# A change to a kernel

A Trainium2 kernel in Tile. Each change is traced through the code before it is run; then its result is given, and at the end why.

## The inputs

From the reference program:

~~~python
D_MODEL = 1024
BATCH = 1
SEQ = 1024
DEPTH = 1
GRID_W = 64
CTX_LEN = 256
D_BRANCH = D_MODEL // 2
NA_HEAD_DIM = 64
NA_HEADS = D_BRANCH // NA_HEAD_DIM
WIN_ROWS = 8
WIN_COLS = 16
Q_COLS = 16
BAND_COLS = min(Q_COLS + WIN_COLS, GRID_W)
SHORT_CONV_W = 3
CONF_CONV_W = 31
N_BRANCH = 3
EPS = 1e-6
NEG_INF = -1e30
A_Q = 0 * D_BRANCH
A_K = 1 * D_BRANCH
A_V = 2 * D_BRANCH
A_Z = 3 * D_BRANCH
B_B = 4 * D_BRANCH
B_C = 5 * D_BRANCH
B_V = 6 * D_BRANCH
B_Z = 7 * D_BRANCH
C_GLU = 8 * D_BRANCH
C_Z = 10 * D_BRANCH
GATES = 11 * D_BRANCH
D_IN = GATES + N_BRANCH * D_MODEL
kernel_name = 'hybrid_na_shortconv_conformer_dit'
_drawn_inputs = setup_inputs
def setup_inputs(seed: int = 0) -> dict:
    key = jax.random.key(seed)
    ks = jax.random.split(key, 20)
    def nrm(k, shape, scale):
        return jax.random.normal(k, shape, jnp.float32) * scale
    return {
        'x': nrm(ks[0], (BATCH, SEQ, D_MODEL), 1.0),
        'c': nrm(ks[1], (BATCH, D_MODEL), 1.0),
        'ctx': nrm(ks[2], (BATCH, CTX_LEN, D_MODEL), 1.0),
        'c_ctx': nrm(ks[3], (D_MODEL,), 1.0),
        'norm_g': 1.0 + nrm(ks[4], (DEPTH, D_MODEL), 0.05),
        'w_ada': nrm(ks[5], (DEPTH, D_MODEL, 3 * D_MODEL), D_MODEL ** -0.5),
        'b_ada': nrm(ks[6], (DEPTH, 3 * D_MODEL), 0.02),
        'w_in': nrm(ks[7], (DEPTH, D_MODEL, D_IN), D_MODEL ** -0.5),
        'q_norm_g': 1.0 + nrm(ks[8], (DEPTH, NA_HEAD_DIM), 0.05),
        'k_norm_g': 1.0 + nrm(ks[9], (DEPTH, NA_HEAD_DIM), 0.05),
        'rpb': nrm(ks[10], (DEPTH, NA_HEADS, 2 * WIN_ROWS - 1, 2 * WIN_COLS - 1), 0.1),
        'conv_short_w': nrm(ks[11], (DEPTH, SHORT_CONV_W, D_BRANCH), SHORT_CONV_W ** -0.5),
        'conv_conf_w': nrm(ks[12], (DEPTH, CONF_CONV_W, D_BRANCH), CONF_CONV_W ** -0.5),
        'conv_conf_b': nrm(ks[13], (DEPTH, D_BRANCH), 0.02),
        'ln_conf_g': 1.0 + nrm(ks[14], (DEPTH, D_BRANCH), 0.05),
        'ln_conf_b': nrm(ks[15], (DEPTH, D_BRANCH), 0.02),
        'w_out_a': nrm(ks[16], (DEPTH, D_BRANCH, D_MODEL), D_BRANCH ** -0.5),
        'w_out_b': nrm(ks[17], (DEPTH, D_BRANCH, D_MODEL), D_BRANCH ** -0.5),
        'w_out_c': nrm(ks[18], (DEPTH, D_BRANCH, D_MODEL), D_BRANCH ** -0.5),
        'w_o': nrm(ks[19], (DEPTH, D_MODEL, D_MODEL), D_MODEL ** -0.5),
    }
def setup_inputs(seed=0):
    import zlib
    import numpy as np
    out = dict(_drawn_inputs(seed))
    spreads = {}
    factors = {'ctx': 3.369,
     'q_norm_g': 8.0,
     'k_norm_g': 8.0,
     'rpb': 49.503,
     'conv_conf_b': 8.0,
     'ln_conf_g': 7.172,
     'ln_conf_b': 27.228}
    for name, (base, spread) in spreads.items():
        noise = np.random.default_rng([zlib.crc32(name.encode()), seed]).standard_normal(out[name].shape)
        drawn = base * np.exp(spread * noise) if base else spread * noise
        out[name] = __import__('jax').numpy.asarray(drawn.astype(out[name].dtype))
    for name, factor in factors.items():
        out[name] = (out[name] * factor).astype(out[name].dtype)
    return out
~~~

## The kernel

This version passes the check below. Parts that the changes do not touch are left out, as marked.

~~~python
from contextlib import ExitStack
import concourse.bass as bass
import concourse.tile as tile
from concourse import mybir
from concourse._compat import with_exitstack
from concourse.masks import make_identity
F32 = mybir.dt.float32
F32R = mybir.dt.float32r
BF16 = mybir.dt.bfloat16
AF = mybir.ActivationFunctionType
ALU = mybir.AluOpType
AX = mybir.AxisListType
PSUM = bass.MemoryType.PSUM
DRAM = bass.MemoryType.DRAM
P = 128
D = 1024
KT = 8
S = 1024
L = 256
EPS = 1e-6
HD = 64
IMG_W = 48
TYPE_OFF = (0, 288, 672)
MASK_N = 960
MASK_PAD = 1024
WARM = 10
NT = 2
ROWS = 14
LAG = 3
EARLY = 6
RAW1 = 6
CTX_AT = (8, 3, 3, 3)
LO_POOL, LO_POOL2, W_POOL = (7,), (4, 5, 6, 7), (0, 1, 2, 4, 5, 6)
CTX_ROWS = {0: 1, 1: 2, 2: 3, 3: 4, 4: 5, 5: 6, 6: 7, 7: 7}
@with_exitstack
def tile_hybrid(ctx: ExitStack, tc, x, xT, cx, cond, crow, ng, w_ada, b_ada, wqkv, wz,
# ... lines 37 to 39 left out
    cst = ctx.enter_context(tc.tile_pool(name="cst", bufs=1))
    hctx = ExitStack()
    hp_pool = hctx.enter_context(tc.tile_pool(name="hT", bufs=1))
    edge = ctx.enter_context(tc.tile_pool(name="edge", bufs=1, side="right"))
    edge.tile([P, 32], F32, name="edge")
    rp = ctx.enter_context(tc.tile_pool(name="rp", bufs=6, side="right"))
    wctx = ExitStack()
    wp = wctx.enter_context(tc.tile_pool(name="w", bufs=9, side="right"))
    dram = ctx.enter_context(tc.tile_pool(name="dram", bufs=1, space=DRAM))
    mctx = ExitStack()
    ps_m = mctx.enter_context(tc.tile_pool(name="ps_m", bufs=2, space=PSUM))
    ps_q = mctx.enter_context(tc.tile_pool(name="ps_q", bufs=1, space=PSUM))
    cst.tile([P, 56], F32, name="pad0")
    ident = cst.tile([P, P], F32, name="ident")
    make_identity(nc, ident)
    ones = cst.tile([P, P], F32, name="ones")
    pool.memset(ones, 1.0)
    half_neg = cst.tile([P, 8], F32, name="half_neg")
    pool.memset(half_neg, -0.5)
    def const(src, shape, name):
        t = cst.tile(shape, F32, name=name)
        nc.sync.dma_start(t, src)
        return t
    def rsqrt_mean(dst, ss, n, k):
        pool.tensor_scalar(out=dst, in0=ss, scalar1=1.0 / n, scalar2=EPS, op0=ALU.mult, op1=ALU.add)
        pool.tensor_tensor(out=dst, in0=dst, in1=half_neg[:, :k], op=ALU.pow)
    def split_chunk(src, n, lo_eng, raw=None):
        wp = state["wp"]
        if raw is None:
            raw = wp.tile([P, 384], F32, tag="wr", name="wr", bufs=3)
            nc.sync.dma_start(raw[:, :n], src)
        hi = wp.tile([P, 384], F32R, tag="wh", name="wh")
        act.copy(hi[:, :n], raw[:, :n])
        lo = wp.tile([P, 384], F32R, tag="wl", name="wl")
        state["lo"] = lo_eng.tensor_tensor(out=lo[:, :n], in0=raw[:, :n], in1=hi[:, :n].bitcast(F32), op=ALU.subtract)
        return hi, lo
    def load_w(src, kts, lo_eng):
        parts = []
        for k0 in range(0, kts, 3):
            n = min(3, kts - k0)
            hi, lo = split_chunk(src[:, k0 * P : (k0 + n) * P], n * P, lo_eng)
            for i in range(n):
                parts.append((hi[:, i * P : (i + 1) * P], lo[:, i * P : (i + 1) * P]))
        return parts
    def mm3(ps, terms):
        n = len(terms)
        for i, (ah, al, bh, bl) in enumerate(terms):
            pe.matmul(ps, ah, bh, start=i == 0, stop=False)
            pe.matmul(ps, ah, bl, start=False, stop=False)
            pe.matmul(ps, al, bh, start=False, stop=i == n - 1)
    def qkv_weights(hp):
        return [split_chunk(wqkv[hp, :, k * 384 : (k + 1) * 384], 384, (dve, pool)[k % 2]) for k in range(KT)]
    vd = [dram.tile([S, P], F32, name=f"vd{i}") for i in range(4)]
    yad = [dram.tile([P, S], F32, name=f"yad{i}") for i in range(4)]
    ud = [dram.tile([P, S], F32, name=f"ud{i}") for i in range(4)]
    zad = [dram.tile([P, S], F32, name=f"zad{i}") for i in range(4)]
    zbd = [dram.tile([P, S], F32, name=f"zbd{i}") for i in range(4)]
    ysd = [[[dram.tile([P, S], F32, name=f"ysd{n}{i}{h}") for h in range(2)] for i in range(4)] for n in range(2)]
    zcd = [dram.tile([P, S], F32, name=f"zcd{i}") for i in range(4)]
    cvd = [dram.tile([P, S], F32, name=f"cvd{i}") for i in range(4)]
    gd = [dram.tile([P, S], F32, name=f"gd{i}") for i in range(3 * KT)]
    td = [[dram.tile([P, 512], F32, name=f"td{i}{j}") for j in range(4)] for i in range(4)]
    ZA, BG, CG, BV, BZ, CA, CGL, CZ, GT = 0, 4, 8, 12, 16, 20, 24, 28, 32
    B512 = [slice(0, 512), slice(512, 1024)]
    state = {"wp": wp}
    qg8 = cst.tile([P, 1], F32, name="qg8")
    kgn = cst.tile([P, 1], F32, name="kgn")
    def qkv(hp, w=None, cts=None, first=(), psc=None, mid=None):
        w = w or qkv_weights(hp)
        qT = a1.tile([P, S], F32, tag="qT", name="qT")
        kT = a1.tile([P, 8, P], F32, tag="kT", name="kT")
        kcT = a1.tile([P, L], F32, tag="kcT", name="kcT")
        tms = []
        def image(ts):
            for t in ts:
# ... lines 115 to 117 left out
                else:
                    ps = ps_m.tile([P, 512], F32, tag="m", name="ps")
                    mm3(ps[:, :384], [(hcols(0, k, sl), hcols(1, k, sl), w[k][0], w[k][1]) for k in range(KT)])
                tm = a1.tile([P, 256], F32, tag="tm", name="tm", bufs=5)
                raw = a1.tile([P, 384], F32, tag="raw", name="raw", bufs=3)
# ... lines 123 to 126 left out
                if t % 4 == 3:
                    hf = t // 4
                    ps = ps_q.tile([P, 512], F32, tag="q", name="psq")
# ... lines 130 to 133 left out
                    ps = ps_q.tile([P, 512], F32, tag="q", name="psk")
# ... lines 135 to 139 left out
        def values():
            vb = a1.tile([P, 8, P], F32, tag="vb", name="vb")
            vsrc = vd[hp].rearrange("(r j c) d -> j r c d", r=16, j=8, c=8)
            for j in range(8):
                nc.sync.dma_start(vb[:, j, :], vsrc[j])
            return vb
        def context():
            if not state["vc"]:
                a1.tile([P, 2 * L], F32R, tag="cht", name="cht", bufs=4)
            state["vc"] = 1
            vc = [a1.tile([P, 2, P], F32R, tag=f"vc{h}", name="vc") for h in range(2)]
            pc = psc or [ps_m.tile([P, 512], F32, tag="m", name="psc"), ps_q.tile([P, 512], F32, tag="q", name="psc")]
            for k in range(KT):
                if cts:
                    cht = cts[k // 2][:, k % 2]
                else:
                    cht = a1.tile([P, 2 * L], F32R, tag="cht", name="cht", bufs=4)
# ... lines 157 to 164 left out
            pst_ = ps_q.tile([P, 512], F32, tag="q", name="pskc")
            for t in range(2):
                tm = a1.tile([P, 256], F32, tag="tm", name="tmc", bufs=5)
                raw = a1.tile([P, 384], F32, tag="raw", name="rawc", bufs=3)
# ... lines 169 to 188 left out
        state[hp] = (qT, kT, kcT, vb, vc)
    def norm(ps, dst, n):
        sq = a1.tile([P, 256], F32, tag="sqh", name="sqh", bufs=1)
        act.activation(sq[:, : n * HD], ps, AF.Square)
        ss = cst.tile([P, 4], F32, tag="ssh", name="ssh", bufs=3)
        dve.tensor_reduce(out=ss[:, :n], in_=sq[:, : n * HD].rearrange("p (h d) -> p h d", d=HD), axis=AX.X, op=ALU.add)
        rsqrt_mean(ss[:, :n], ss[:, :n], HD, n)
        dve.tensor_tensor(out=dst.rearrange("p (h d) -> p h d", d=HD), in0=ps.rearrange("p (h d) -> p h d", d=HD),
                          in1=ss[:, :n].rearrange("p (h o) -> p h o", o=1).broadcast_to([P, n, HD]), op=ALU.mult)
    hlf = [[hp_pool.tile([P, 2, 512], F32R, name=f"ha{k}") for k in range(KT)]]
    def hcols(part, k, sl):
        o = sl.start // 512
        return hlf[o][k][:, part, sl.start - o * 512 : sl.stop - o * 512]
    chd = dram.tile([KT, P, 2 * L], F32, name="chd")
    def tmp(name="tmp"):
        return rp.tile([P, 512], F32, tag="tmp", name=name)
    a1ctx = ExitStack()
    a1 = a1ctx.enter_context(tc.tile_pool(name="a1", bufs=1))
    A_t = cst.tile([P, KT, 2], F32, name="A_t")
    state["vc"] = 0
    B_t = cst.tile([P, KT, 2], F32, name="B_t")
    def glu(i, load=None):
        for _ in glu_steps(i, load):
            pass
    def glu_steps(i, load=None):
# ... lines 214 to 216 left out
        for b in range(2):
            ps = ps_m.tile([P, 512], F32, tag="m", name="gps")
# ... lines 219 to 224 left out
        for b in range(2):
            ps = ps_m.tile([P, 512], F32, tag="m", name="aps")
# ... lines 227 to 229 left out
    with tc.tile_pool(name="st", bufs=1) as st, tc.tile_pool(name="ps_t", bufs=1, space=PSUM) as pst:
        zr = rp.tile([P, 512], F32R, tag="tmp", name="zr")
        dve.tensor_copy(zr, half_neg[:, 0:1].broadcast_to([P, 512]))
        warm = pst.tile([P, 512], F32, tag="t", name="warm", bufs=NT)
        for i in range(WARM):
            pe.matmul(warm, zr[:, :P], zr, start=True, stop=True)
        def row4k(name, dt=F32):
            return st.tile([P, D], dt, tag="row", name=name, bufs=ROWS)
        def four(t):
            return t.rearrange("p (a b n) -> p a b n", a=2, b=2)
        def two(t):
            return t.rearrange("p (a n) -> p a n", a=2)
        cond_t = const(cond, [P, KT, 2], "cond_t")
        sig = cst.tile([P, KT, 2], F32, name="sig")
        act.activation(sig, cond_t, AF.Sigmoid)
        dve.tensor_tensor(out=cond_t, in0=cond_t, in1=sig, op=ALU.mult)
        def silu_rows(i):
            r = row4k("sc1") if i else st.tile([P, D], F32, name="sc")
            for h in range(2):
                ps = pst.tile([P, 512], F32, tag="t", name="c_ps", bufs=NT)
                for k in range(4):
                    pe.transpose(out=ps[:, k * P : k * P + P], in_=cond_t[:, 4 * h + k, i : i + 1].broadcast_to([P, P]), identity=ident)
                if i:
                    act.copy(r[:, B512[h]], ps)
                else:
                    dve.tensor_copy(r[:, B512[h]], ps)
            return four(r)
        def load_w_ada(k):
            ws = []
            for j in (1, 0):
                w = four(hp_pool.tile([P, D], F32, tag=f"hb{7 - 2 * k - j}", name="wada") if 2 * k + j < EARLY else row4k("wada"))
                nc.sync.dma_start(w, four(w_ada[j, k]))
                ws.append(w)
            return ws
        def load_x(src, t, x_):
            nc.sync.dma_start(x_, four(src[t * P : (t + 1) * P, :]))
            return x_
        def normed(xt, eng=dve):
            sq = st.tile([P, 2, 2, 256], BF16, tag="sq", name="sq")
            ss = st.tile([P, 1], F32, tag="ss", name="ss", bufs=2)
            act.activation(sq, xt, AF.Square, accum_out=ss)
            rs = st.tile([P, 1], F32, tag="rs", name="rs", bufs=2)
            rsqrt_mean(rs, ss, D, 1)
            eng.tensor_scalar(out=xt, in0=xt, scalar1=rs, scalar2=None, op0=ALU.mult)
            return xt
        def modulated(k, tiles, i, hi, lo, on=act, sub=dve):
            n = len(tiles) * P
            pt = pst.tile([P, 512], F32, tag="t", name="xT_ps", bufs=NT)
# ... lines 278 to 281 left out
            xh = st.tile([P, 512], F32, tag="xh", name="xh", bufs=3)
# ... lines 283 to 290 left out
        b1 = cst.tile([P, KT], F32, name="b1")
        pool.tensor_scalar(out=b1, in0=b_t[:, 8:16], scalar1=1.0, scalar2=None, op0=ALU.add)
        x0 = [load_x(x, t, four(a1.tile([P, D], F32, tag=("qT", "kT", "vb")[t], name="xt")) if t < 3 else four(row4k("xt"))) for t in range(4)]
        wa = [load_w_ada(0)]
        scx = silu_rows(1)
        first = [ps_m.tile([P, 512], F32, tag="m", name="ps") for t in range(2)]
        first += [pst.tile([P, 512], F32, tag="k", name="ps", bufs=3) for t in range(3)]
        first.append(ps_q.tile([P, 512], F32, tag="q", name="ps"))
        dx = st.tile([P, KT, 2], F32, name="dx")
        w0 = []
        def image_ada(k):
            junk = st.tile([P, 2, 2, 256], BF16, tag="junk", name="junk", bufs=1)
            da = st.tile([P, 2], F32, tag="da", name="da", bufs=2)
            for j in range(2):
                dve.scalar_tensor_tensor(out=junk, in0=wa[k][j], scalar=1.0, in1=sc, op0=ALU.mult, op1=ALU.mult,
                                         accum_out=da[:, j : j + 1])
            dve.tensor_scalar(out=A_t[:, k, 0:1], in0=da[:, 0:1], scalar1=b1[:, k : k + 1], scalar2=ng_t[:, k : k + 1], op0=ALU.add, op1=ALU.mult)
            state["ada"] = dve.tensor_scalar(out=B_t[:, k, 0:1], in0=da[:, 1:2], scalar1=b_t[:, k : k + 1], scalar2=None, op0=ALU.add)
        def ctx_ada(i):
            k, j = i // 2, i % 2
            w, d = wa[k][j], dx[:, k, j : j + 1]
            if i not in CTX_ROWS:
                junk = st.tile([P, 2, 2, 256], BF16, tag="junk", name="junk", bufs=1)
                dve.scalar_tensor_tensor(out=junk, in0=w, scalar=1.0, in1=scx, op0=ALU.mult, op1=ALU.mult, accum_out=d)
            else:
                pool.tensor_tensor(out=w, in0=w, in1=scx, op=ALU.mult)
                sq = st.tile([P, 2, 2, 256], BF16, tag="sq", name="sq")
                act.activation(sq, w, AF.Identity, accum_out=d)
# ... lines 319 to 322 left out
        def outer(k, ts):
            for t in ts:
                o, sl = first[t][:, :384], slice(t * P, t * P + P)
                pe.matmul(o, hcols(0, k, sl), w0[k][0], start=k == 0, stop=False)
                pe.matmul(o, hcols(0, k, sl), w0[k][1], start=False, stop=False)
                pe.matmul(o, hcols(1, k, sl), w0[k][0], start=False, stop=k == KT - 1)
        hlf.append([])
        def second(k):
            hlf[1].append(hp_pool.tile([P, 2, 512], F32R, tag=f"hb{k}", name=f"hb{k}"))
            modulated(k, x1, 0, hcols(0, k, slice(512, 768)), hcols(1, k, slice(512, 768)), act, (dve, pool)[k in LO_POOL2])
            outer(k, (4, 5))
# ... lines 334 to 361 left out
        def rest_image():
            x1 = [normed(load_x(x, t, four(row4k("xt")))) for t in (6, 7)]
            for k in range(KT):
                modulated(k, x1, 0, hcols(0, k, slice(768, S)), hcols(1, k, slice(768, S)), (act, dve)[k % 4 > 0])
# ... lines 366 to 371 left out
        def load_rows(src):
            hi, lo = row4k("ghi", F32R), row4k("glo", F32R)
            for o in range(0, D, 384):
                sl = slice(o, min(o + 384, D))
                raw = wp.tile([P, 384], F32, tag="wr", name="wr", bufs=3)
                n = sl.stop - o
                nc.sync.dma_start(raw[:, :n], src[:, sl])
                act.copy(hi[:, sl], raw[:, :n])
                dve.tensor_tensor(out=lo[:, sl], in0=raw[:, :n], in1=hi[:, sl].bitcast(F32), op=ALU.subtract)
            return [(hi[:, k * P : k * P + P], lo[:, k * P : k * P + P]) for k in range(KT)]
        def context_h():
            for k in range(0, KT, 2):
                c = two(row4k("ch0", F32R))
                for i in range(2):
                    modulated(k + i, xc, 1, c[:, i, :L], c[:, i, L:], dve, pool)
                nc.sync.dma_start(chd[k : k + 2].rearrange("k p n -> p k n"), c.bitcast(F32))
                ch0.append(c)
        def middle():
            g = glu_steps(0, load_rows)
            for c in (0, 1, 0):
                context_h() if c else next(g, None)
# ... lines 393 to 397 left out
        qkv(0, w0, ch0, first, [pst.tile([P, 512], F32, tag="k", name="psc", bufs=3) for _ in range(2)], middle)
        w1 = [split_chunk(wqkv[1, :, k * 384 : k * 384 + 384], 384, (dve, pool)[k % 2], w1raw[k] if k < RAW1 else None)
              for k in range(KT)]
    with tc.tile_pool(name="at", bufs=1, reuse_waits="tile") as at, \
            tc.tile_pool(name="ps_s", bufs=1, space=PSUM) as ps_s, \
            tc.tile_pool(name="ps_p", bufs=2, space=PSUM) as ps_p:
        mk = []
        mka = at.tile([P, 2, MASK_PAD], BF16, name="mka")
# ... lines 406 to 414 left out
        for h in range(2):
            t = at.tile([P, S], F32R, name=f"qlz{h}")
# ... lines 417 to 419 left out
        for i in range(4):
            t = at.tile([P, 768], F32, name=f"pbuf{i}")
# ... lines 422 to 424 left out
        def stacks(hp, h):
# ... lines 426 to 428 left out
            qd = at.tile([P, S], F32R, tag=f"qd{h}", name="qd")
            ql = qlz[h]
            ks = at.tile([P, 8, P], F32R, tag=f"ks{h}", name="ks")
            kc = at.tile([P, L], F32R, tag=f"kc{h}", name="kc")
            vs = at.tile([P, 8, P], F32R, tag=f"vs{h}", name="vs")
# ... lines 434 to 443 left out
        def attend(hp):
            ya = at.tile([P, 16, 64], F32, tag="ya", name="ya", bufs=1)
            for h in range(2):
# ... lines 447 to 451 left out
                for hf in range(2):
                    v = at.tile([P, 12, IMG_W], F32, tag="vimg", name="vimg", bufs=2)
                    nc.sync.dma_start(v, rpbs[head, :, 4 - 4 * hf : 16 - 4 * hf])
                    vt.append(v)
                for cb in range(4):
# ... lines 457 to 461 left out
                    for hf in range(2):
                        bias = at.tile([P, 384], F32, tag="bias", name="bias", bufs=3)
# ... lines 464 to 467 left out
                        sl = ps_s.tile([P, 512], F32, tag="sl", name="sl")
                        sc = ps_s.tile([P, 512], F32, tag="sc", name="sc")
# ... lines 470 to 476 left out
                        mn = cst.tile([P, 4], F32, tag="mn", name="mn", bufs=4)
# ... lines 478 to 490 left out
                    py = ps_s.tile([P, 512], F32, tag="py", name="py")
                    for g in range(0, n + 2, 2):
                        m = min(2, n + 2 - g)
                        pp = ps_p.tile([P, 512], F32, tag="pp", name="pp")
# ... lines 495 to 499 left out
                        ph = at.tile([P, 512], F32R, tag="ph", name="ph", bufs=3)
                        act.copy(ph[:, : m * 256], pp[:, : m * 256])
                        plo = at.tile([P, 512], F32R, tag="plo", name="plo", bufs=3)
                        dve.tensor_tensor(out=plo[:, : m * 256], in0=pp[:, : m * 256], in1=ph[:, : m * 256].bitcast(F32), op=ALU.subtract)
                        for c in range(m):
                            a = chunks[g + c][1]
                            cs_ = slice(c * 256, c * 256 + 256)
                            pe.matmul(py[:, :256], a, ph[:, cs_], start=g + c == 0, stop=False)
                            state["py"] = pe.matmul(py[:, :256], a, plo[:, cs_], start=False, stop=g + c == n + 1)
                    yl = at.tile([P, 256], F32, tag="yl", name="yl", bufs=2)
                    act.copy(yl[hs], py[os, :256])
                    dve.tensor_tensor(out=ya[hs, :, cb * 16 : cb * 16 + 16],
                                      in0=py[hs, :256].rearrange("p (r c) -> p r c", c=16),
                                      in1=yl[hs].rearrange("p (r c) -> p r c", c=16), op=ALU.add)
            nc.sync.dma_start(yad[hp], ya.rearrange("p r c -> p (r c)"))
        def plain(ct, dst, gate=False):
            w = load_w(wz[ct], KT, pool)
            for b in range(2):
                ps = ps_m.tile([P, 512], F32, tag="m", name="zaps")
                mm3(ps, [(w[k][0], w[k][1], hcols(0, k, B512[b]), hcols(1, k, B512[b])) for k in range(KT)])
                t = tmp("flt")
                act.activation(t, ps, AF.Sigmoid)
                if not gate:
                    dve.tensor_tensor(out=t, in0=ps, in1=t, op=ALU.mult)
                nc.sync.dma_start(dst[:, B512[b]], t)
        def h_sums(j):
            def whole(o, k):
                t = tmp("hsum")
                pool.tensor_tensor(out=t, in0=hlf[o][k][:, 0].bitcast(F32), in1=hlf[o][k][:, 1].bitcast(F32), op=ALU.add)
                return t
            def less(i, a, b):
                pool.tensor_tensor(out=b, in0=a, in1=b, op=ALU.subtract)
                nc.sync.dma_start(td[i][j], b)
            t1, b12 = whole(0, j), whole(1, j)
            less(0, b12, t1)
            b22 = whole(1, 4 + j)
            less(2, b22, b12)
            less(1, b22, t1)
            b21 = whole(0, 4 + j)
            less(3, b21, t1)
        for hp in range(4):
            attend(hp)
            if hp < 3:
                qkv(hp + 1, w1 if hp == 0 else None)
            if hp < 3:
                with tc.issue_after(state["bias"].ins):
                    for j in ((0,), (1, 2), (3,))[hp]:
                        h_sums(j)
# ... lines 548 to 554 left out
    sp = sctx.enter_context(tc.tile_pool(name="sp", bufs=1, reuse_waits="tile"))
# ... lines 556 to 558 left out
    def s512(name, tag="s", bufs=5, dt=F32):
        return sp.tile([P, 512], dt, tag=tag, name=name, bufs=bufs)
    def split(hi, lo, src, eng):
        act.copy(hi, src)
        eng.tensor_tensor(out=lo, in0=src, in1=hi.bitcast(F32), op=ALU.subtract)
    def sub(eng, dst, a, b):
        eng.tensor_tensor(out=dst, in0=a, in1=b, op=ALU.subtract)
    def pair(t):
        return t[:, 0], t[:, 1]
    B11 = [pair(hlf[0][j]) for j in range(4)]
    B21 = [pair(hlf[0][4 + j]) for j in range(4)]
    B22 = [pair(hlf[1][4 + j]) for j in range(4)]
    T = [[pair(sp.tile([P, 2, 512], F32R, name=f"T{i}_{j}")) for j in range(4)] for i in (1, 2, 3)]
    T4 = [pair(hlf[1][j]) for j in range(4)]
    def load_t(blocks, i):
        for j in range(4):
            hi, lo = blocks[j]
            nc.sync.dma_start(lo.bitcast(F32), td[i][j])
            split(hi, lo, lo.bitcast(F32), dve)
    for i in (1, 0, 2):
        load_t(T[i], i)
    with tc.issue_after(state["py"].ins):
        for i in (6, 7):
            plain(GT + 2 * KT + i, gd[2 * KT + i], True)
    mctx.close()
    wctx.close()
    gctx = ExitStack()
    wq = gctx.enter_context(tc.tile_pool(name="wq", bufs=1, side="right", reuse_waits="tile"))
    ps_g = gctx.enter_context(tc.tile_pool(name="ps_g", bufs=6, space=PSUM, reuse_waits="tile"))
    ps_c = gctx.enter_context(tc.tile_pool(name="ps_c", bufs=1, space=PSUM, reuse_waits="tile"))
    def bank(name):
        return ps_g.tile([P, 512], F32, tag="g", name=name)
    def conv_steps():
        for i in range(4):
            u = sp.tile([P, 1056], F32, tag="upad", name="upad", bufs=2)
# ... lines 594 to 596 left out
            acc = [ps_c.tile([P, 512], F32, tag=f"cv{b}", name="cv") for b in range(2)]
            for j in range(31):
                for b in range(2):
                    src = u[:, j + b * 512 : j + b * 512 + 512]
                    if j == 0:
                        dve.tensor_scalar(out=acc[b], in0=src, scalar1=cf_t[:, i, 0:1], scalar2=None, op0=ALU.mult)
                    else:
                        dve.scalar_tensor_tensor(out=acc[b], in0=src, scalar=cf_t[:, i, j : j + 1], in1=acc[b], op0=ALU.mult, op1=ALU.add)
                yield
            for b in range(2):
                y = ev("cvo")
                act.activation(y, acc[b], AF.Identity, bias=cfb_t[:, i : i + 1])
                nc.sync.dma_start(cvd[i][:, B512[b]], y)
    conv = conv_steps()
    def conv_step(n):
        for _ in range(n):
            next(conv, None)
    def wsplit(src, eng):
        hi = wq.tile([P, 512], F32R, tag="wh", name="wh", bufs=8)
        lo = wq.tile([P, 512], F32R, tag="wl", name="wl", bufs=8)
        split(hi, lo, src, eng)
        return hi, lo
    def product(ps, w, blocks, first, last):
        for j in range(4):
            ks = slice(j * P, j * P + P)
            wh, wl = w[0][:, ks], w[1][:, ks]
            bh, bl = blocks[j]
            pe.matmul(ps, wh, bh, start=first and j == 0, stop=False, skip_group_check=True)
            pe.matmul(ps, wh, bl, start=False, stop=False, skip_group_check=True)
            pe.matmul(ps, wl, bh, start=False, stop=last and j == 3, skip_group_check=True)
    def add(ps, t, name):
        o = tmp(name)
        dve.tensor_tensor(out=o, in0=ps, in1=t, op=ALU.add)
        return o
    def ev(name):
        return sp.tile([P, 512], F32, tag="ev", name=name, bufs=4)
    def group(ct0, ct1, use0, use1, few=pool):
        raw = []
        for ct in (ct0, ct1):
            r = wq.tile([P, D], F32, tag="wr", name="wr", bufs=3)
            nc.sync.dma_start(r, wz[ct])
            raw += [r[:, :512], r[:, 512:]]
        a11, a12, a21, a22 = raw
        s1, s2, s3, s4 = (s512(f"s{i}") for i in (1, 2, 3, 4))
        a = bank("ga")
        product(a, wsplit(a11, pool), B11, True, True)
        p1 = ev("p1")
        act.copy(p1, a)
        pool.tensor_tensor(out=s1, in0=a21, in1=a22, op=ALU.add)
        sub(pool, s2, s1, a11)
        f = bank("gf")
        product(f, wsplit(s2, pool), T[1], True, True)
        u2 = ev("u2")
        dve.tensor_tensor(out=u2, in0=f, in1=p1, op=ALU.add)
        yield
        c = bank("gc")
        product(c, wsplit(s1, pool), T[0], True, True)
        v = ev("v")
        dve.tensor_tensor(out=v, in0=c, in1=u2, op=ALU.add)
        sub(pool, s3, a11, a21)
        d = bank("gd")
        product(d, wsplit(s3, pool), T[2], True, True)
        use1(1, add(d, v, "c22"))
        conv_step(4)
        product(a, wsplit(a12, pool), B21, False, True)
        use0(0, a)
        sub(few, s4, a12, s2)
        e = bank("ge")
        product(e, wsplit(s4, dve), B22, True, True)
        use0(1, add(e, v, "c12"))
        yield
        product(d, wsplit(a22, few), T4, False, True)
        use1(0, add(d, u2, "c21"))
        conv_step(3)
    def last_two(cts, uses):
        raw, sums = [], []
        for n, (ct0, ct1) in enumerate(cts):
            r = []
            for ct in (ct0, ct1):
                t = sp.tile([P, S], F32, tag="y", name="wry", bufs=2) if n else wq.tile([P, D], F32, tag="wr", name="wr", bufs=3)
                nc.sync.dma_start(t, wz[ct])
                r += [t[:, :512], t[:, 512:]]
            raw.append(r)
        two = range(2)
        def s_(n, a, b, op, name):
            t = s512(name)
            pool.tensor_tensor(out=t, in0=a, in1=b, op=op)
            return t
        x, y, z, d, a = ([None] * 2 for _ in range(5))
        s1 = [s_(n, raw[n][2], raw[n][3], ALU.add, "s1") for n in two]
        for n in two:
            c = bank("gc")
            product(c, wsplit(s1[n], pool), T[0], True, True)
            x[n] = ev("px")
            act.copy(x[n], c)
        s2 = [s_(n, s1[n], raw[n][0], ALU.subtract, "s2") for n in two]
        for n in two:
            f = bank("gf")
            product(f, wsplit(s2[n], pool), T[1], True, True)
            y[n] = ev("py")
            act.copy(y[n], f)
            dve.tensor_tensor(out=x[n], in0=f, in1=x[n], op=ALU.add)
        s3 = [s_(n, raw[n][0], raw[n][2], ALU.subtract, "s3") for n in two]
        for n in two:
            d[n] = bank("gd")
            product(d[n], wsplit(s3[n], pool), T[2], True, True)
            z[n] = add(d[n], x[n], "pz")
        for n in two:
            product(d[n], wsplit(raw[n][3], pool), T4, False, True)
            dve.tensor_tensor(out=y[n], in0=d[n], in1=y[n], op=ALU.add)
        for n in two:
            a[n] = bank("ga")
            product(a[n], wsplit(raw[n][0], pool), B11, True, True)
            for t in (x[n], z[n], y[n]):
                dve.tensor_tensor(out=t, in0=a[n], in1=t, op=ALU.add)
            uses[n][1](1, z[n])
            uses[n][1](0, y[n])
        s4 = [s_(n, raw[n][1], s2[n], ALU.subtract, "s4") for n in two]
        for n in two:
            product(a[n], wsplit(raw[n][1], pool), B21, False, True)
            uses[n][0](0, a[n])
        for n in two:
            e = bank("ge")
            product(e, wsplit(s4[n], dve), B22, True, True)
            dve.tensor_tensor(out=x[n], in0=e, in1=x[n], op=ALU.add)
            uses[n][0](1, x[n])
    open_ = []
    def run(*args):
        g = group(*args)
        next(g)
        if open_:
            next(open_.pop(), None)
        next(g)
        open_.append(g)
    def gate_out(i):
        def use(b, t):
            o = tmp("gate") if b == 0 else t
            act.activation(o, t, AF.Sigmoid)
            nc.sync.dma_start(gd[i][:, B512[b]], o)
        return use
    def zc_out(i):
        def use(b, t):
            o = tmp("zc")
            act.activation(o, t, AF.Sigmoid)
            dve.tensor_tensor(out=o, in0=t, in1=o, op=ALU.mult)
            nc.sync.dma_start(zcd[i][:, B512[b]], o)
        return use
    gates = iter([KT + k for k in range(KT)] + list(range(KT)) + [2 * KT + k for k in range(KT - 2)])
    def gate_pair():
        i, j = next(gates), next(gates)
        run(GT + i, GT + j, gate_out(i), gate_out(j))
    def spill_split(t, n, i, b, eng):
        hi, lo = (s512(nm, "hs", 4, F32R) for nm in ("ysh", "ysl"))
        split(hi, lo, t, eng)
        for h, o in enumerate((hi, lo)):
            nc.sync.dma_start(ysd[n][i][h][:, B512[b]], o.bitcast(F32))
    def a_result(i, b):
        if i < 4:
            y, z = ev("yain"), ev("zain")
            nc.sync.dma_start(y, yad[i][:, B512[b]])
            nc.sync.dma_start(z, zad[i][:, B512[b]])
            pool.tensor_tensor(out=y, in0=z, in1=y, op=ALU.mult)
            spill_split(y, 1, i, b, pool)
    def b_start(i):
        u = sp.tile([P, 1026], F32, tag="bu", name="bu", bufs=1)
        pool.memset(u[:, 0:1], 0.0)
        pool.memset(u[:, 1025:1026], 0.0)
        held = {}
        def meet(b, t):
            if b == 0 and b not in held:
                c = tmp("c11")
                act.copy(c, t)
                t = c
            if b in held:
                pool.tensor_tensor(out=u[:, 1 + b * 512 : 513 + b * 512], in0=held[b], in1=t, op=ALU.mult)
            held[b] = t
        run(CG + i, BV + i, meet, meet, dve)
        return u
    def b_end(i, u):
        y = sp.tile([P, S], F32, tag="y", name="by", bufs=2)
# ... lines 777 to 779 left out
        def last(b, t):
            z = ev("zb")
            nc.sync.dma_start(z, zbd[i][:, B512[b]])
            (pool if b else dve).tensor_tensor(out=z, in0=t, in1=z, op=ALU.mult)
            pool.tensor_tensor(out=z, in0=z, in1=y[:, B512[b]], op=ALU.mult)
            spill_split(z, 0, i, b, dve)
        g = next(gates)
        run(BG + i, GT + g, last, gate_out(g), dve)
    halves = [(i, b) for i in range(4) for b in range(2)]
# ... lines 789 to 796 left out
    for i in range(5):
        if i in (0, 2):
            run(CZ + i, CZ + i + 1, zc_out(i), zc_out(i + 1))
        else:
            gate_pair()
        conv_step(1)
        a_result(*halves.pop(0))
    next(open_.pop(), None)
    conv_step(200)
    rest = list(gates)
    last_two([(GT + rest[0], GT + rest[1]), (GT + rest[2], GT + rest[3])],
             [(gate_out(rest[0]), gate_out(rest[1])), (gate_out(rest[2]), gate_out(rest[3]))])
    gctx.close()
    sctx.close()
    hctx.close()
    wp = ctx.enter_context(tc.tile_pool(name="w2", bufs=9, side="right", reuse_waits="tile"))
    state["wp"] = wp
    kinds = (("mt", 8), ("cv", 4), ("ya0", 4), ("yb", 8), ("ya1", 4), ("bp", 0))
    pools = {n: (ctx.enter_context(tc.tile_pool(name=n, bufs=1, reuse_waits="tile")), k) for n, k in kinds}
    bp = pools["bp"][0]
    ps_x = ctx.enter_context(tc.tile_pool(name="ps_x", bufs=6, space=PSUM, reuse_waits="tile"))
    ps_l = ctx.enter_context(tc.tile_pool(name="ps_l", bufs=2, space=PSUM, reuse_waits="tile"))
    def big(name, n=S, dt=F32):
        return bp.tile([P, n], dt, tag="big", name=name, bufs=10)
    def of(kind, name, dt=F32R):
        p, k = pools[kind]
        return p.tile([P, S], dt, tag=kind, name=name, bufs=k)
    lng_t = const(lng, [P, 4], "lng_t")
    lnb_t = const(lnb, [P, 4], "lnb_t")
    cst.tile([P, 16], F32, name="pad1")
    onesr = cst.tile([P, P], F32R, name="onesr")
    cst.tile([P, 112], F32, name="pad2")
    act.copy(onesr, ones)
    def loaded(src, name, t=None):
        t = big(name) if t is None else t
        nc.sync.dma_start(t, src)
        return t
    def loaded_y(n, i, name):
        out = []
        for h in range(2):
            t = of(("ya0", "ya1")[i // 2] if n else "yb", name)
            nc.sync.dma_start(t.bitcast(F32), ysd[n][i][h])
            out.append(t)
        return out
    mt = [None] * KT
    mfin = []
    def merge(br, ys, beside=lambda dm, b: None):
        for dm in range(KT):
            w = load_w(wout[br, dm], 4, dve if dm % 2 else pool)
            gs = loaded(gd[br * KT + dm], "gs")
            if br == 1:
                mt[dm] = of("mt", "mt", F32)
            for b in range(2):
                sl = B512[b]
                ps = ps_x.tile([P, 512], F32, tag="x", name="ops")
                mm3(ps, [(w[k][0], w[k][1], ys[k][0][:, sl], ys[k][1][:, sl]) for k in range(4)])
                if br == 1:
                    dve.tensor_tensor(out=mt[dm][:, sl], in0=ps, in1=gs[:, sl], op=ALU.mult)
                else:
                    dve.tensor_tensor(out=gs[:, sl], in0=ps, in1=gs[:, sl], op=ALU.mult)
                    (pool if br == 0 else dve).tensor_tensor(out=mt[dm][:, sl], in0=mt[dm][:, sl], in1=gs[:, sl], op=ALU.add)
                beside(dm, b)
            if br == 2:
                place = ("ya0", "ya0", "ya1", "ya1", "cv", "cv", None, None)[dm]
                mh, ml = (of(place, n) if place else big(n, dt=F32R) for n in ("mh", "ml"))
                for b in range(2):
                    split(mh[:, B512[b]], ml[:, B512[b]], mt[dm][:, B512[b]], dve)
                mfin.append((mh, ml))
    yb_s = [loaded_y(0, i, "yb") for i in range(4)]
    cv = []
    yc_s = []
    ya_s = []
    gate = cst.tile([P, KT], F32, name="gate")
    def ltmp(name):
        return bp.tile([P, 512], F32, tag="ltmp", name=name, bufs=2)
    def col_sums(src_fn, res):
        for b in range(2):
            ps = ps_l.tile([P, 512], F32, tag="l", name="sums")
            ready = []
            def total(i, hi, lo):
                pe.matmul(ps, onesr, hi, start=i == 0, stop=False)
                pe.matmul(ps, onesr, lo, start=False, stop=i == 3)
            for i in range(4):
                s = src_fn(i, b)
                hi = bp.tile([P, 512], F32R, tag="lnh", name="lnh", bufs=3)
                lo = bp.tile([P, 512], F32R, tag="lnl", name="lnl", bufs=3)
                split(hi, lo, s, dve)
                ready.append((i, hi, lo))
                if i:
                    total(*ready.pop(0))
                yield
            total(*ready.pop(0))
            res.append(ps)
    def square(i, b):
        t = ltmp("sq")
        act.activation(t, cv[i][:, B512[b]], AF.Square)
        return t
    def norm_steps():
        cv.extend(loaded(cvd[i], "cvin", of("cv", "cvin", F32)) for i in range(4))
        yield
        sums = []
        yield from col_sums(lambda i, b: cv[i][:, B512[b]], sums)
        for b in range(2):
            for i in range(4):
                dve.scalar_tensor_tensor(out=cv[i][:, B512[b]], in0=sums[b], scalar=-1.0 / 512, in1=cv[i][:, B512[b]], op0=ALU.mult, op1=ALU.add)
                yield
        sums = []
        yield from col_sums(square, sums)
        var = cst.tile([P, KT], F32, name="var")
        for b in range(2):
            for t in range(4):
                j = ltmp("junk")
                dve.tensor_tensor_reduce(j[:, :P], sums[b][:, t * P : (t + 1) * P], ident, 1.0, 0.0, ALU.mult, ALU.add,
                                         var[:, b * 4 + t : b * 4 + t + 1])
            yield
        rsqrt_mean(var, var, 512, KT)
        yield
        rstd = []
        diags = []
        for b in range(2):
            j = ltmp("diag")
            for t in range(4):
                dve.tensor_scalar(out=j[:, t * P : t * P + P], in0=ident, scalar1=var[:, b * 4 + t : b * 4 + t + 1], scalar2=None, op0=ALU.mult)
            diags.append(j)
        yield
        yield
        for b in range(2):
            ps = ps_l.tile([P, 512], F32, tag="l", name="rstd")
            pe.matmul(ps, ones, diags[b], start=True, stop=True)
            rstd.append(ps)
        yield
        for i in range(4):
            z = loaded(zcd[i], "zcin")
            yh, yl_ = (of("yb", n) for n in ("ych", "ycl"))
            for b in range(2):
                c = cv[i][:, B512[b]]
                dve.tensor_tensor(out=c, in0=rstd[b], in1=c, op=ALU.mult)
                t = ltmp("lsg")
                act.activation(t, c, AF.Sigmoid, bias=lnb_t[:, i : i + 1], scale=lng_t[:, i : i + 1])
                act.activation(c, c, AF.Identity, bias=lnb_t[:, i : i + 1], scale=lng_t[:, i : i + 1])
                pool.tensor_tensor(out=c, in0=c, in1=t, op=ALU.mult)
                yield
                pool.tensor_tensor(out=z[:, B512[b]], in0=z[:, B512[b]], in1=c, op=ALU.mult)
                split(yh[:, B512[b]], yl_[:, B512[b]], z[:, B512[b]], dve)
                yield
            yc_s.append((yh, yl_))
    def gate_steps():
        cr = big("cr")
        nc.sync.dma_start(cr, crow[0:1, :].broadcast_to([P, D]))
        crs = big("crs")
        act.activation(crs, cr, AF.Sigmoid)
        pool.tensor_tensor(out=crs, in0=crs, in1=cr, op=ALU.mult)
        for k in range(KT):
            gw = big("gw")
            nc.sync.dma_start(gw, w_ada[2, k])
            yield
            dve.tensor_tensor_reduce(gw, gw, crs, 1.0, 0.0, ALU.mult, ALU.add, gate[:, k : k + 1])
        dve.tensor_tensor(out=gate, in0=gate, in1=b_t[:, 16:24], op=ALU.add)
    steps = norm_steps()
    gsteps = gate_steps()
    def beside_b(dm, b):
        if (dm, b) == (4, 0):
            ya_s.extend(loaded_y(1, i, "ya") for i in range(4))
        for _ in range(3 if dm > 1 else 0):
            next(steps, None)
    def beside_a(dm, b):
        for _ in range(1 + b):
            next(steps, None)
    merge(1, yb_s, beside_b)
    merge(0, ya_s, beside_a)
    for _ in steps:
        pass
    merge(2, yc_s, lambda dm, b: next(gsteps, None))
    for _ in gsteps:
        pass
    for dm in range(KT):
        w = load_w(wo[dm], KT, pool if dm % 2 else dve)
        xr = big("xr")
        nc.sync.dma_start(xr, xT[dm])
        for b in range(2):
            ps = ps_x.tile([P, 512], F32, tag="x", name="fin")
            sl = B512[b]
            mm3(ps, [(w[k][0], w[k][1], mfin[k][0][:, sl], mfin[k][1][:, sl]) for k in range(KT)])
            o = tmp("o")
            dve.scalar_tensor_tensor(out=o, in0=ps, scalar=gate[:, dm : dm + 1], in1=xr[:, sl], op0=ALU.mult, op1=ALU.add)
            nc.sync.dma_start(out[dm, :, sl], o)
def _mask():
    import numpy as np
    m = np.zeros((2, P, MASK_N), np.float32)
    for hf in range(2):
        for ty, cb in enumerate((0, 1, 3)):
            j0, j1 = max(0, 2 * cb - 1), min(8, 2 * cb + 3)
            r = np.arange(8)[:, None] + 8 * hf
            kr = np.arange(12)[None, :] + 4 * hf
            rs = np.clip(r - 4, 0, 8)
            okr = (kr >= rs) & (kr < rs + 8)
            c = np.arange(16)[:, None] + 16 * cb
            kc = np.arange(j0 * 8, j1 * 8)[None, :]
            st = np.clip(c - 8, 0, 48)
            okc = ((kc >= st) & (kc < st + 16)).reshape(16, j1 - j0, 8)
            ok = okr[:, None, None, :, None] & okc[None, :, :, None, :]
            n = (j1 - j0) * 96
            m[hf, :, TYPE_OFF[ty] : TYPE_OFF[ty] + n] = np.where(ok, 0.0, 1e30).reshape(P, n)
    return m
def arrays(i):
# ... lines 1002 to 1009 left out
    return {
        "x": c(x),
        "xT": c(x.T).reshape(KT, P, S),
        "cx": c(a["ctx"][0]),
        "cond": c(np.stack([a["c"][0], a["c_ctx"]], -1).reshape(KT, P, 2).transpose(1, 0, 2)),
        "crow": c(a["c"].reshape(1, D)),
# ... lines 1016 to 1019 left out
        "wz": c(w_in[:, 1536:].reshape(KT, P, 56, P).transpose(2, 1, 0, 3)).reshape(56, P, D),
        "wout": c(np.stack([a[n][0] for n in ("w_out_a", "w_out_b", "w_out_c")])
                  .reshape(3, 4, P, KT, P).transpose(0, 3, 2, 1, 4)).reshape(3, KT, P, 512),
        "wo": c(a["w_o"][0].reshape(KT, P, KT, P).transpose(2, 1, 0, 3)).reshape(KT, P, D),
        "qg": c(np.tile(a["q_norm_g"][0], 2).reshape(P, 1)),
        "kg": c(np.tile(a["k_norm_g"][0], 2).reshape(P, 1)),
# ... lines 1026 to 1033 left out
def build(ins):
    import concourse.bacc as bacc
    nc = bacc.Bacc("TRN2", target_bir_lowering=False, num_devices=1, dynamic_dma_scratch_size=1024)
    aps = {n: nc.dram_tensor(f"in_{n}", v.shape, F32, kind="ExternalInput").ap() for n, v in ins.items()}
    out = nc.dram_tensor("out_0", (KT, P, S), F32, kind="ExternalOutput").ap()
    with tile.TileContext(nc, schedule_with_timeline_sim=True) as tc:
        tile_hybrid(tc, **aps, out=out)
    return nc
def kernel(**inputs):
    from concourse.bass_utils import run_bass_kernel_spmd
    import numpy as np
    ins = arrays(inputs)
    nc = build(ins)
    r = run_bass_kernel_spmd(nc, [{f"in_{n}": v for n, v in ins.items()}], core_ids=[0])
    return np.ascontiguousarray(r.results[0]["out_0"].reshape(D, S).T).reshape(1, S, D)
~~~

## The check

Each version is built for the chip and then run in the instruction-level simulator with its race detector on. The run must end, and the outputs must be finite and agree with the reference within bounds. A version can fail by a data race, a semaphore race, a deadlock, NaN or inf, wrong values, a read of memory that it has not written, or a refusal by the build. The simulator fills memory that was never written with NaN and refuses most reads of bytes that still belong to an earlier tile. Tile gives a tile its slot at its first write; tiles of one tag take their slots in the order in which the code first writes them, while other ready work may be reordered; a deadlock over slots is found when the kernel is built.

## Change 1, to the kernel above

~~~diff
--- before.py
+++ after.py
@@ -809,15 +809,26 @@
     gctx.close()
     sctx.close()
     hctx.close()
-    wp = ctx.enter_context(tc.tile_pool(name="w2", bufs=9, side="right", reuse_waits="tile"))
-    state["wp"] = wp
+    w2 = ctx.enter_context(tc.tile_pool(name="w2", bufs=1, side="right", reuse_waits="tile"))
+    def wraw(src):
+        raw = w2.tile([P, 512], F32, tag="wr", name="wr", bufs=4)
+        nc.sync.dma_start(raw, src)
+        return raw
+    def w512(src, eng):
+        hi = w2.tile([P, 512], F32R, tag="wh", name="wh", bufs=6)
+        lo = w2.tile([P, 512], F32R, tag="wl", name="wl", bufs=6)
+        split(hi, lo, src, eng)
+        return hi, lo
+    def load4(src, eng):
+        hi, lo = w512(wraw(src), eng)
+        return [(hi[:, k * P : k * P + P], lo[:, k * P : k * P + P]) for k in range(4)]
     kinds = (("mt", 8), ("cv", 4), ("ya0", 4), ("yb", 8), ("ya1", 4), ("bp", 0))
     pools = {n: (ctx.enter_context(tc.tile_pool(name=n, bufs=1, reuse_waits="tile")), k) for n, k in kinds}
     bp = pools["bp"][0]
     ps_x = ctx.enter_context(tc.tile_pool(name="ps_x", bufs=6, space=PSUM, reuse_waits="tile"))
     ps_l = ctx.enter_context(tc.tile_pool(name="ps_l", bufs=2, space=PSUM, reuse_waits="tile"))
     def big(name, n=S, dt=F32):
-        return bp.tile([P, n], dt, tag="big", name=name, bufs=10)
+        return bp.tile([P, n], dt, tag="big", name=name, bufs=11)
     def of(kind, name, dt=F32R):
         p, k = pools[kind]
         return p.tile([P, S], dt, tag=kind, name=name, bufs=k)
@@ -842,7 +853,7 @@
     mfin = []
     def merge(br, ys, beside=lambda dm, b: None):
         for dm in range(KT):
-            w = load_w(wout[br, dm], 4, dve if dm % 2 else pool)
+            w = load4(wout[br, dm], dve if dm % 2 else pool)
             gs = loaded(gd[br * KT + dm], "gs")
             if br == 1:
                 mt[dm] = of("mt", "mt", F32)
@@ -854,14 +865,23 @@
                     dve.tensor_tensor(out=mt[dm][:, sl], in0=ps, in1=gs[:, sl], op=ALU.mult)
                 else:
                     dve.tensor_tensor(out=gs[:, sl], in0=ps, in1=gs[:, sl], op=ALU.mult)
-                    (pool if br == 0 else dve).tensor_tensor(out=mt[dm][:, sl], in0=mt[dm][:, sl], in1=gs[:, sl], op=ALU.add)
+                    (pool if br == 0 or b == 0 else dve).tensor_tensor(out=mt[dm][:, sl], in0=mt[dm][:, sl], in1=gs[:, sl], op=ALU.add)
                 beside(dm, b)
             if br == 2:
-                place = ("ya0", "ya0", "ya1", "ya1", "cv", "cv", None, None)[dm]
-                mh, ml = (of(place, n) if place else big(n, dt=F32R) for n in ("mh", "ml"))
-                for b in range(2):
-                    split(mh[:, B512[b]], ml[:, B512[b]], mt[dm][:, B512[b]], dve)
-                mfin.append((mh, ml))
+                j = dm % 4
+                if dm < 4:
+                    part(MB11, "ya0", j, mt[j][:, :512])
+                    pool.tensor_tensor(out=mt[j][:, :512], in0=mt[j][:, 512:], in1=mt[j][:, :512], op=ALU.subtract)
+                    part(MT1, "ya1", j, mt[j][:, :512])
+                else:
+                    part(MB21, "cv", j, mt[dm][:, :512])
+                    part(MB22, None, j, mt[dm][:, 512:])
+    MB11, MB21, MB22, MT1, MT2, MT3, MT4 = ([None] * 4 for _ in range(7))
+    def part(blocks, kind, j, src):
+        t = of(kind, "mb") if kind else big("mb", dt=F32R)
+        t = t.rearrange("p (a n) -> p a n", a=2)
+        blocks[j] = pair(t)
+        split(*blocks[j], src, dve)
     yb_s = [loaded_y(0, i, "yb") for i in range(4)]
     cv = []
     yc_s = []
@@ -961,7 +981,8 @@
             next(steps, None)
     def beside_a(dm, b):
         for _ in range(1 + b):
-            next(steps, None)
+            if next(steps, 0) == 0:
+                next(gsteps, None)
     merge(1, yb_s, beside_b)
     merge(0, ya_s, beside_a)
     for _ in steps:
@@ -969,17 +990,68 @@
     merge(2, yc_s, lambda dm, b: next(gsteps, None))
     for _ in gsteps:
         pass
-    for dm in range(KT):
-        w = load_w(wo[dm], KT, pool if dm % 2 else dve)
-        xr = big("xr")
-        nc.sync.dma_start(xr, xT[dm])
-        for b in range(2):
-            ps = ps_x.tile([P, 512], F32, tag="x", name="fin")
-            sl = B512[b]
-            mm3(ps, [(w[k][0], w[k][1], mfin[k][0][:, sl], mfin[k][1][:, sl]) for k in range(KT)])
+    def third_sums(blocks, kind, a, b):
+        for j in range(4):
+            dve.tensor_tensor(out=b(j), in0=a(j), in1=b(j), op=ALU.subtract)
+            part(blocks, kind, j, b(j))
+    first, second = (lambda j: mt[j][:, :512]), (lambda j: mt[j][:, 512:])
+    b21, b22 = (lambda j: mt[4 + j][:, :512]), (lambda j: mt[4 + j][:, 512:])
+    def fin_bank(name):
+        return ps_x.tile([P, 512], F32, tag="x", name=name)
+    def part_sum(name):
+        return bp.tile([P, 512], F32, tag=("lnh", "lnl")[state["ps"] % 2], name=name, bufs=3)
+    def fin(d0):
+        def put(n, b, t):
             o = tmp("o")
-            dve.scalar_tensor_tensor(out=o, in0=ps, scalar=gate[:, dm : dm + 1], in1=xr[:, sl], op0=ALU.mult, op1=ALU.add)
-            nc.sync.dma_start(out[dm, :, sl], o)
+            dve.scalar_tensor_tensor(out=o, in0=t, scalar=gate[:, d0 + n : d0 + n + 1], in1=xr[n][:, B512[b]], op0=ALU.mult, op1=ALU.add)
+            nc.sync.dma_start(out[d0 + n, :, B512[b]], o)
+        state["ps"] = state.get("ps", 1) + 1
+        a11, a12, a21, a22 = (wraw(wo[d0 + n][:, B512[h]]) for n in range(2) for h in range(2))
+        s12, s34 = big("s12"), big("s34")
+        s1, s2, s3, s4 = s12[:, :512], s12[:, 512:], s34[:, :512], s34[:, 512:]
+        a = fin_bank("fa")
+        product(a, w512(a11, pool), MB11, True, True)
+        p1 = part_sum("p1")
+        act.copy(p1, a)
+        pool.tensor_tensor(out=s1, in0=a21, in1=a22, op=ALU.add)
+        c = fin_bank("fc")
+        product(c, w512(s1, pool), MT1, True, True)
+        v = part_sum("v")
+        dve.tensor_tensor(out=v, in0=c, in1=p1, op=ALU.add)
+        sub(pool, s2, s1, a11)
+        sub(pool, s4, a12, s2)
+        e = fin_bank("fe")
+        product(e, w512(s4, pool), MB22, True, True)
+        x = part_sum("x")
+        act.copy(x, e)
+        product(a, w512(a12, pool), MB21, False, True)
+        xr = [loaded(xT[d0 + n], "xr") for n in range(2)]
+        put(0, 0, a)
+        sub(pool, s3, a11, a21)
+        yield
+        f = fin_bank("ff")
+        product(f, w512(s2, pool), MT2, True, True)
+        dve.tensor_tensor(out=v, in0=f, in1=v, op=ALU.add)
+        dve.tensor_tensor(out=p1, in0=f, in1=p1, op=ALU.add)
+        pool.tensor_tensor(out=x, in0=x, in1=v, op=ALU.add)
+        put(0, 1, x)
+        d = fin_bank("fd")
+        product(d, w512(s3, pool), MT3, True, True)
+        dve.tensor_tensor(out=v, in0=d, in1=v, op=ALU.add)
+        put(1, 1, v)
+        yield
+        product(d, w512(a22, pool), MT4, False, True)
+        dve.tensor_tensor(out=p1, in0=d, in1=p1, op=ALU.add)
+        put(1, 0, p1)
+        yield
+    third_sums(MT2, "yb", b22, first)
+    f0, f1, f2, f3 = (fin(d) for d in (0, 2, 4, 6))
+    next(f0)
+    third_sums(MT3, "yb", b22, second)
+    next(f1)
+    third_sums(MT4, "mt", b21, first)
+    for f in (f0, f1, f0, f2, f1, f2, f3, f3, f2, f3):
+        next(f)
 def _mask():
     import numpy as np
     m = np.zeros((2, P, MASK_N), np.float32)
~~~

### Trace

1. Hunks in order.
 - Pool `w2` goes from `bufs=9` to `bufs=1` with tags `wr` (4 × [P,512]), `wh` (6) and `wl` (6). `state["wp"] = wp` is removed there. `wraw`, `w512` and `load4` are new. `big` goes from 10 to 11 slots.
 - `merge` calls `load4` in place of `load_w`.
 - In `merge`, the br 2 add for b == 0 moves to `pool`. `mh`/`ml` give way to `part` tiles in `ya0`, `ya1`, `cv` and `big`.
 - `beside_a` advances `gsteps` once `steps` is exhausted.
 - The final loop becomes four `fin` generators, seven products each, on tags `x`, `wr`, `wh`, `wl`, `big`, `lnh`, `lnl`, `tmp` and new `yb` and `mt` tiles.

2. SBUF space, in bytes per partition.
 - The kinds take 28 × 4096 = 114688. `bp` takes 11 × 4096 + 2 × 2048 + 6 × 2048 = 61440. `w2` takes 16 × 2048 = 32768. `rp` takes 12288 and `edge` 128. The sum is 221312.
 - The Trainium skill (SBUF) gives 229376 active. `build` passes `dynamic_dma_scratch_size=1024`; read as bytes per partition, that leaves 228352, so 7040 for `cst`.
 - The printed `cst` tiles come to about 2.8 KiB; some `cst` lines are left out (such as `b_t` and `cf_t`).
 - The old total on the same lines was 4608 bytes smaller. Nothing printed shows an overflow.

3. Is the algebra of the new blocks right?
 - For dm < 4, MB11 takes B11. Then `mt[j][:, :512]` becomes B12 − B11 and goes into MT1.
 - `third_sums(MT2, "yb", b22, first)` gives B22 − T1 = T2. MT3 gets B22 − B12. MT4 gets B21 − T2.
 - In `fin`, s1 = a21 + a22, s2 = s1 − a11, s3 = a11 − a21 and s4 = a12 − s2.
 - The four outputs are a11·B11 + a12·B21, then P1 + s1T1 + s2T2 + s4B22, then P1 + s2T2 + s1T1 + s3T3, then P1 + s2T2 + s3T3 + a22T4.
 - These match `group` term by term: `v` holds c + p1, then adds f, and x adds `v` before d is added. The algebra closes.

4. Does `product(a, w512(a12, pool), MB21, False, True)` accumulate properly?
 - `first` is False, so no start is raised. Bank `fa` had its start on `MB11` and keeps its data, since `p1` only copied it.
 - Bank `fd` likewise gets T3 and then T4 on top, after `v` has read it. The bits stay set, so the adds land.

5. Slots for the new block tiles.
 - MB11 takes 4 of `ya0` and MT1 takes 4 of `ya1`, both free once `merge(0)` has read `ya_s`. MB21 takes 4 of `cv`, free after `for _ in steps`.
 - MT2 and MT3 take 8 of `yb`, free after `merge(2)` has read `yc_s`.
 - MT4 asks for a ninth `mt` tile while `mt[0]` is its own source. Is that a cycle? At j = 0 the subtract reads `mt[4][:, :512]`, and that is the last access to `mt[4]`: its B22 half was read by the MT2 and MT3 calls earlier. One slot is therefore free before the copy, since slots come from a free pool, and the same holds for `mt[5]` at j = 1. This closes.

6. `beside_a`: `next(steps, 0) == 0` is true only on exhaustion, since a yield returns None. `gate_steps` writes `cr` and `crs` before its first `next` returns, and `gate` is complete after `for _ in gsteps`. Names are fine: `load_w` has no later caller needing `state["wp"]`, and the reuse of `first` comes after `outer` has run.

7. Engines: the `pool` add in `merge` reads and writes `mt` and `gs`, both SBUF. `put` and the `dve` adds read a single PSUM operand. `pool` subtracts in `fin` are all on SBUF. This closes.

8. `big` during `fin`.
 - Four `mb` tiles are held, leaving 7. f0 stage 1 takes `s12`, `s34`, xr0 and xr1 (4). f1 stage 1 takes `s12`, `s34` and xr0 (7), and its xr1 lacks a slot.
 - That xr1 is read only in f1 stage 2 (`put(1, 1, v)`), while f0 stage 2 frees f0's `s12` and `s34` with no new `big` tile. Taken alone, this wait can be met.

9. `wr` during `fin`, with 4 slots.
 - f0 stage 1 fills all four with a11, a12, a21 and a22.
 - The last reads in f0 are: a11 in `sub(pool, s3, a11, a21)`, stage 1; a21 the same; a12 in `w512(a12, pool)`, stage 1; a22 in `product(d, w512(a22, pool), MT4, False, True)`, stage 3.
 - `next(f1)` asks for four more. Its a11, a12 and a21 get the three freed slots. Its a22 must wait for f0's a22, that is, for the split in f0 stage 3.

10. Can f0 stage 3 run before f1 stage 1 is finished?
 - The calls after `next(f1)` begin `(f0, f1, f0, ...)`, so f0 stage 3 comes after f1 stage 1 and stage 2 in the code.
 - Reordering of ready work is possible, but the split in f0 stage 3 first writes a `wh` tile and a `wl` tile.
 - The code's `wh` order is: f1 a11, f1 s1, f1 s4, f1 a12, f0 s2, f0 s3, f1 s2, f1 s3, f0 a22. Tiles of one tag are first written in that order.
 - The tile for f1 s1 is written from `pool.tensor_tensor(out=s1, in0=a21, in1=a22, op=ALU.add)`, which needs f1's a22.
 - The loop is thus: f1 a22 load → slot of f0 a22 → f0 stage 3 split → its `wh` turn → f1 s1 split → f1 s1 → f1 a22 load.
 - A fifth free `wr` slot would be needed, and `bufs=4` gives none. `merge` leaves no spare, as the four slots are the whole tag. The cycle stands on every schedule that keeps tag order.

11. PSUM: `x` has 6 banks. f0 and f1 stage 1 use three each, all released in stage 1 by `put`, `v` and `x`. Part sums take three of `lnh` for f0 and three of `lnl` for f1. No second fault is met.

12. Weighing: algebra, accumulation, engines and the other slots close. The `wr` tag with four slots meets an a22 that lives into stage 3 while the next generator loads four, and the `wh` order closes the ring. The forecast is a deadlock over slots, found when the kernel is built.

Verdict before the run: it deadlocks (chance of passing: 6 in 100).

### Result

The version deadlocked.

~~~text
DeadlockException: Deadlock detected!
Tile wr_11412 (needed by I-11413, InstDMACopy from kernel.py::815) is waiting for a slot of tag 'wr' (without tag= or offset=, a tile's tag is its name) of pool 'w2' (bufs=4); all of that tag's slots are held by wr_11302, wr_11406, wr_11408, wr_11410.
If the tiles on a line above must be live at the same time, raise bufs= for their tag or give some of them another tag.
  line 1118, in kernel: nc = build(ins)
  line 1111, in build: with tile.TileContext(nc, schedule_with_timeline_sim=True) as tc:
~~~

## Trying a fix

Steps 9 and 10 found this: wr_11412 is f1's a22, wr_11302 is f0's a22, and wr_11406, wr_11408 and wr_11410 are f1's other three. All four slots of w2's wr are held, so a repair must supply a fifth.

~~~diff
--- before.py
+++ after.py
@@ -812,5 +812,5 @@
     w2 = ctx.enter_context(tc.tile_pool(name="w2", bufs=1, side="right", reuse_waits="tile"))
     def wraw(src):
-        raw = w2.tile([P, 512], F32, tag="wr", name="wr", bufs=4)
+        raw = w2.tile([P, 512], F32, tag="wr", name="wr", bufs=5)
         nc.sync.dma_start(raw, src)
         return raw
~~~

Five slots hold one old a22 and four new tiles. f2 starts after f0's last stage and f3 after f1's, so never more than five are needed. The waits on big, x, lnh and lnl end in earlier stages. Space grows by 2048 to 223360, leaving 4992 of step 2's 228352 for cst, likely enough. The left-out cst lines and values masked by the early stop are the remaining risks; a pass is likely. Chance of passing: 86 in 100.

The patched version passed the check.

The run confirms the build ends and the output agrees; the patched version was not run on a chip. The patch cures the fault and gives up 2048 bytes per partition. The forecast's guess at left-out `cst` lines held. "a repair must supply a fifth" is false: loading a22 again before `product(d, w512(a22, pool), MT4, False, True)` would free the first copy after `s1`. "The waits on big, x, lnh and lnl end in earlier stages" is false for `big`: the load of f1's xr1 stands in f1 stage 1 and gets its slot from f0 stage 2, which the code writes later; that stage needs no new `big` tile and nothing that reads f1's xr1, so the wait ends.

## Why change 1 failed

By the check's rule, tiles of one tag are first written in code order; where no other slot can come free for the waiting load, a release whose own tile stands, in another tag's order, here `wh`, behind a tile that needs that load never comes.

Before the change the last loop took its weights through `load_w`, where `split_chunk` splits each raw tile right after its load, so in code order each `wr` tile had its last read before the next load.

On a chip. The build stops while the instructions are being ordered, so no program exists and nothing reaches a chip.

The trace in hindsight. The forecast of the trace was right, by the right cause; steps 9 and 10 decided it. The slot count matches the four holders in the message; the `wh` order and the ring are read from the code, as the message names only `wr`.

Step 7 is false in "`put` and the `dve` adds read a single PSUM operand": of four `put` calls only `put(0, 0, a)` reads PSUM, while x, v and p1 are SBUF tiles. The step's conclusion stands, since no instruction there reads two PSUM operands.

Step 8 is false in "That xr1 is read only in f1 stage 2": `put(1, 0, p1)` in stage 3 reads `xr[1]` as well. Its conclusion stands, since the first read is still in stage 2.

The passing run of the patched version settles the question of space that step 2 left open over the left-out `cst` lines, since 2048 bytes more still fit. It also shows that MT4 gets its slots, as step 5 says, and that the 11 `big` slots of step 8 are enough. No second fault showed.

To carry over. When generators that share a slot tag are interleaved, list each tile's last read by stage, and check that the tiles still held plus the next generator's loads fit in `bufs`; if not, see whether the release depends on the waiting load, through data or through a tag's write order.
